# A change to a kernel

A Trainium2 kernel in raw Bass for eight cores. Each change is traced through the code before it is run; then its result is given, and at the end why.

## The inputs

From the reference program:

~~~python
D_MODEL = 1024
BATCH = 16
SEQ = 2048
DEPTH = 1
CTX_LEN = 256
GRID_W = 64
D_FOURIER = 512
N_FOURIER_GROUPS = 4
FOURIER_GROUP = D_FOURIER // N_FOURIER_GROUPS
D_RET = 512
N_RET_HEADS = 4
RET_HEAD_DIM = D_RET // N_RET_HEADS
D_MIX = D_FOURIER + D_RET
IN_SPLITS = (D_FOURIER, 2 * D_FOURIER, 2 * D_FOURIER + D_RET,
             2 * D_FOURIER + 2 * D_RET, 2 * D_FOURIER + 3 * D_RET)
D_IN = 2 * D_FOURIER + 4 * D_RET
RET_CHUNK = 128
ROPE_BASE = 10000.0
QK_SCALE = RET_HEAD_DIM ** -0.5
EPS = 1e-6
def setup_inputs(seed: int = 0) -> dict:
    key = jax.random.key(seed)
    ks = jax.random.split(key, 16)
    n = jax.random.normal
    base_gamma = 1.0 - 2.0 ** (-5.0 - np.arange(N_RET_HEADS, dtype=np.float32))
    base_logit = jnp.asarray(np.log(base_gamma / (1.0 - base_gamma)), jnp.float32)
    return {
        "x": n(ks[0], (BATCH, SEQ, D_MODEL), jnp.float32),
        "c": n(ks[1], (BATCH, D_MODEL), jnp.float32),
        "ctx": n(ks[2], (BATCH, CTX_LEN, D_MODEL), jnp.float32),
        "c_ctx": n(ks[3], (D_MODEL,), jnp.float32),
        "w_ada": n(ks[4], (DEPTH, D_MODEL, 3 * D_MODEL), jnp.float32) * (0.5 * D_MODEL ** -0.5),
        "b_ada": n(ks[5], (DEPTH, 3 * D_MODEL), jnp.float32) * 0.01,
        "g_pre": 1.0 + 0.02 * n(ks[6], (DEPTH, D_MODEL), jnp.float32),
        "g_post": 1.0 + 0.02 * n(ks[7], (DEPTH, D_MODEL), jnp.float32),
        "w_in": n(ks[8], (DEPTH, D_MODEL, D_IN), jnp.float32) * D_MODEL ** -0.5,
        "w_fourier": n(ks[9], (DEPTH, N_FOURIER_GROUPS, FOURIER_GROUP, FOURIER_GROUP), jnp.float32) * FOURIER_GROUP ** -0.5,
        "decay_logit": base_logit[None, None, :] + 0.05 * n(ks[10], (DEPTH, 2, N_RET_HEADS), jnp.float32),
        "ret_gn_gain": 1.0 + 0.02 * n(ks[11], (DEPTH, D_RET), jnp.float32),
        "w_out": n(ks[12], (DEPTH, D_MIX, D_MODEL), jnp.float32) * D_MIX ** -0.5,
    }
~~~

## The kernel

This version passes the check below. Parts that the changes do not touch are left out, as marked.

~~~python
import numpy as np
from contextlib import ExitStack
import concourse.bass as bass
import concourse.mybir as mybir
from concourse.bass_utils import run_bass_kernel_spmd
F32 = mybir.dt.float32
BF16 = mybir.dt.bfloat16
I32 = mybir.dt.int32
ALU = mybir.AluOpType
ACTF = mybir.ActivationFunctionType
N_CORES = 8
NB = 2
L = 2048
D = 1024
LC = 256
NT = L // 128
QK_SCALE = 128.0 ** -0.5
EPS = 1e-6
TOT = 205 * 1024
def host_consts():
    c = {}
    c["c_ident"] = np.eye(128, dtype=np.float32)
# ... lines 23 to 33 left out
    K = np.zeros((16, 4, 2, 2, 16, 4))
# ... lines 35 to 39 left out
    KE = np.zeros((16, 4, 2, 2, 16))
# ... lines 41 to 54 left out
    COS = np.concatenate([cosr, cosc], axis=1)
    SIN = np.concatenate([-sinr, -sinc, sinr, sinc], axis=1)
# ... lines 57 to 69 left out
    c["c_qn"] = np.tile(np.concatenate([m + 1, 128 - m])[None, :], (128, 1)).astype(np.float32)
    return c
def head_columns():
    d = np.arange(128).reshape(2, 2, 32).transpose(1, 0, 2).reshape(128)
    cols = [np.arange(1024)]
    for h in range(4):
        for i, order in ((0, d), (1, d), (2, np.arange(128)), (3, np.arange(128))):
            cols.append(1024 + 512 * i + 128 * h + order)
    return np.concatenate(cols)
CONST_SHAPES = {"c_ident": [128, 128], "c_R1": [128, 2048], "c_M": [128, 288], "c_CS": [128, 256],
                "c_cos": [128, 1024], "c_sin": [128, 2048], "c_pn": [128, 256], "c_idx": [128, 8],
                "c_qn": [128, 256]}
class Sems:
    def __init__(self, nc, stack, counted):
        self.nc, self.stack, self.counted = nc, stack, counted
        self.handle, self.total, self.value = {}, {}, {}
    def sem(self, name):
        if name not in self.handle:
            self.handle[name] = self.stack.enter_context(self.nc.semaphore("s_" + name))
            self.total[name] = 0
        return self.handle[name]
    def up(self, *event, by=1):
        h = self.sem(event[0])
        self.total[event[0]] += by
        assert event not in self.value, event
        self.value[event] = self.total[event[0]]
        return h
    def at(self, event):
        return 1 if self.counted is None else self.counted[event]
class Queue:
    def __init__(self, e, s):
        self.e, self.s, self.had = e, s, {}
    def wait_ge(self, *events):
        for event in events:
            if event is None:
                continue
            h, v = self.s.sem(event[0]), self.s.at(event)
            if self.had.get(event[0], 0) < v:
                self.had[event[0]] = v
                self.e.wait_ge(h, v)
class Banks:
    def __init__(self):
        self.freed_by = {}
    def take(self, k, *event):
        was = self.freed_by.get(k)
        self.freed_by[k] = event
        return was
class Ring:
    def __init__(self, *banks):
        self.banks, self.n = banks, 0
    def next(self):
        self.n += 1
        return self.banks[self.n % len(self.banks)]
class Mem:
    def __init__(self, nc, st):
        def din(name, shape):
            return nc.dram_tensor(name, shape, F32, kind="ExternalInput").ap()
# ... lines 127 to 140 left out
        self.out = nc.dram_tensor("out", [NB, L, D], F32, kind="ExternalOutput").ap()
        self.gg_scr = nc.dram_tensor("gg_scr", [NB, D], F32).ap()
        R = st.enter_context(nc.sbuf_tensor("R", [128, TOT // 2], BF16))
        self.R, self.R32, self.RI = R, R.bitcast(F32), R.bitcast(I32)
        self.PS = st.enter_context(nc.psum_tensor("ps", [128, 4096], F32))
        PSB = self.PS.bitcast(BF16)
        self.ps = [self.PS[:, 512 * i:512 * i + 512] for i in range(8)]
# ... lines 148 to 150 left out
        take = self.take
# ... lines 152 to 179 left out
        self.ssq, self.sd, self.rs, self.oss, self.osd, self.ors = [[v32(take(8), 2) for _ in range(2)]
                                                                    for _ in range(6)]
# ... lines 182 to 189 left out
        self.hTc = v16(o_mix, 4096).rearrange("p (k n) -> p k n", k=8)
        self.ck = v16(o_mix + 8192, 1024).rearrange("p (b s t d) -> p b s t d", b=2, s=2, t=2)
        self.cv = v16(o_mix + 10240, 512).rearrange("p (b t e) -> p b t e", b=2, t=2)
        self.tmpD = [v32(o_mix + 8192 + 512 * i, 128) for i in range(4)]
        self.tmpQ = v32(o_mix + 10240, 1024).rearrange("p (h s n) -> p h s n", h=4, s=2)
# ... lines 195 to 204 left out
        self.DT = v16(o_DT, 512).rearrange("p (h n) -> p h n", h=4)
        self.QD = v16(o_QD, 1024).rearrange("p (h s n) -> p h s n", h=4, s=2)
        self.qn = v32(o_qn, 256)
        self.R1 = v16(o_R1, 2048).rearrange("p (r c) -> p r c", r=16)
# ... lines 209 to 225 left out
        self.shT = v32(o_shT, 24).rearrange("p (k r) -> p k r", k=8)
        self.S0 = v32(o_S0, 2048).rearrange("p (b h s e) -> p b h s e", b=2, h=4, s=2)
        self.GG = [v32(o_S0 + b * 4096, 1024) for b in range(NB)]
        o = P0
        self.U = [v16(o + 1024 * i, 512) for i in range(2)]
        self.X = [v16(o + 24576 + 1024 * i, 512) for i in range(4)]
# ... lines 232 to 240 left out
        self.S = v16(take(8192), 4096).rearrange("p (s c e) -> p s c e", s=2, c=16)
        self.PT = v16(take(4096), 2048).rearrange("p (c n) -> p c n", c=16)
        self.O = self.PT
        self.st = [[v32(take(512), 128) for _ in range(2)] for _ in range(2)]
        self.bn = v32(take(16 * 6 * 4), 96).rearrange("p (c s) -> p c s", c=16)
# ... lines 246 to 251 left out
        self.junk = v16(o + 55808, 1024)
        self.y = [v32(o + d, 1024) for d in (2048, 6144, 28672, 32768, 36864, 40960, 45056, 49152)]
        self.xr = [v32(o_WINR + 4096 * i, 1024) for i in range(4)] + [v32(o + d, 1024) for d in (10240, 14336, 18432)]
    def take(self, nbytes):
        o = self.off
        self.off += (nbytes + 63) // 64 * 64
        return o
    def v16(self, o, n):
        return self.R[:, o // 2: o // 2 + n]
    def v32(self, o, n):
        return self.R32[:, o // 4: o // 4 + n]
    def vi(self, o, n):
        return self.RI[:, o // 4: o // 4 + n]
    def small(self, n):
        o = self.take(4 * n)
        return self.v32(o, n), self.vi(o, n)
    def W(self, ic, c0, c1):
        if c1 <= 1024:
            return self.WINF[:, ic, c0:c1]
        h = (c0 - 1024) // 512
        return self.WINR[h][:, ic, c0 - 1024 - 512 * h:c1 - 1024 - 512 * h]
GROUP_OF_X = [0, 1, 3, 4]
CTX_GROUP = 2
def sp_program(q, s, M):
    dma = q.e.dma_start
    for out, in_ in ((M.cT, M.cT_d), (M.pn, M.cd["c_pn"]), (M.idx, M.cd["c_idx"]),
                     (M.dl, M.dl_d.partition_broadcast(128)), (M.bT, M.bT_d),
                     (M.gpre, M.gpre_d), (M.gn, M.gn_d), (M.qn, M.cd["c_qn"])):
        dma(out=out, in_=in_).then_inc(s.up("small", s.total.get("small", 0), by=16), 16)
    for u in range(20):
        g, t = u // 4, u % 4
        if u == 4:
            q.wait_ge(("wada5",))
        if u >= 8:
            q.wait_ge(("xn0", u - 8))
        src = M.ctx[t // 2, t % 2 * 128:(t % 2 + 1) * 128, :]
        if g != CTX_GROUP:
            n = 4 * GROUP_OF_X.index(g) + t
            src = M.x[0, n * 128:(n + 1) * 128, :]
        dma(out=M.xa[u % 8], in_=src).then_inc(s.up("xa%d" % (u % 8), u, by=16), 16)
    q.wait_ge(("xn0", 19))
    dma(out=M.gg_row[0:2, :], in_=M.bgate_d.partition_broadcast(2)).then_inc(s.up("gvec", 0, by=16), 16)
    dma(out=M.gp_row[0:2, :], in_=M.gpost_d.partition_broadcast(2)).then_inc(s.up("gvec", 1, by=16), 16)
    q.wait_ge(("rgate", 0, 1, 0))
    dma(out=M.out[0], in_=M.x[0]).then_inc(s.up("xcopy", by=16), 16)
    q.wait_ge(("gg", 1))
    dma(out=M.gg_scr, in_=M.gg_row[0:2, :]).then_inc(s.up("ggw", by=16), 16)
    def shuffle(b, r):
        if r == 0:
            q.wait_ge(("score", b, 3, 3), ("QD", b, 3, 3))
        q.wait_ge(("X", b, r))
        dma(out=M.Xs[0][8 * r:8 * r + 8, :, :], in_=M.X[r % 4][0:64, :]).then_inc(s.up("shuf%d" % (r % 4), b, r, 0, by=16), 16)
        dma(out=M.Xs[1][8 * r:8 * r + 8, :, :], in_=M.X[r % 4][64:128, :]).then_inc(s.up("shuf%d" % (r % 4), b, r, by=16), 16)
    def load_GG(b):
        q.wait_ge(("ggw",), ("state0", b, 3, 0), ("state1", b, 3, 15), ("S0c", b, 3))
        dma(out=M.GG[b], in_=M.gg_scr[b].partition_broadcast(128)).then_inc(s.up("ggr", b, by=16), 16)
    def load_xb(t):
        if t < 3:
            q.wait_ge(("out", 0, 3, 0))
        elif t == 3:
            for r in range(12, 16):
                q.wait_ge(("shuf%d" % (r % 4), 0, r))
        else:
            q.wait_ge(("xn", t - 4))
        dma(out=M.xb[t % 4], in_=M.x[1, t * 128:(t + 1) * 128, :]).then_inc(s.up("xb%d" % (t % 4), t, by=16), 16)
# ... lines 317 to 325 left out
    def load_xr(t):
        if t < 4:
            q.wait_ge(("rgate", 1, 1, 3))
        elif t < 7:
            q.wait_ge(("out", 1, 3, 0))
        else:
            q.wait_ge(("yx", t - 7))
        dma(out=M.xr[t % 7], in_=M.x[1, t * 128:(t + 1) * 128, :]).then_inc(s.up("xr%d" % (t % 7), t, by=16), 16)
# ... lines 334 to 349 left out
def pool_program(q, s, M):
# ... lines 351 to 353 left out
    def load_head(b, h):
        dma(out=M.WINR[h], in_=win_v[:, :, 1024 + 512 * h:1536 + 512 * h]).then_inc(s.up("winr%d" % h, b, by=16), 16)
# ... lines 356 to 359 left out
    for out, in_ in ((M.COS, M.cd["c_cos"].rearrange("p (t d) -> p t d", t=NT)),
                     (M.SIN, M.cd["c_sin"].rearrange("p (t d) -> p t d", t=NT)), (M.Mbf, M.cd["c_M"]),
                     (M.CSbf, M.cd["c_CS"]), (M.wfbf, M.wf_d.rearrange("g c d -> c g d"))):
        dma(out=out, in_=in_).then_inc(s.up("const", s.total.get("const", 0), by=16), 16)
    def loads(b, h, sd, p):
        if b == 0 and (h, sd, p) == (0, 0, 1):
            load_head(0, 1)
            q.wait_ge(("xn0", 15))
            dma(out=M.WADG, in_=wada_v[:, :, 2048:3072]).then_inc(s.up("wadg", by=16), 16)
            load_head(0, 2)
        if b == 0 and (h, sd, p) == (1, 0, 0):
            load_head(0, 3)
            dma(out=M.R1, in_=M.cd["c_R1"].rearrange("p (r c) -> p r c", r=16)).then_inc(s.up("r1", by=16), 16)
        if b == 0 and (h, sd, p) == (2, 0, 0):
            q.wait_ge(("ggp", 1))
            dma(out=M.WINF, in_=win_v[:, :, 0:1024]).then_inc(s.up("winf", by=16), 16)
# ... lines 376 to 378 left out
    for b in range(NB):
        def start(h):
            if (b, h) == (1, 0):
                q.wait_ge(("oy6", 0, 14), ("oy7", 0, 15))
            elif h:
                q.wait_ge(("out", b, h - 1, 0))
            q.wait_ge(("S0", h))
            e.tensor_copy(out=M.S[:, 0, 0, :], in_=M.S0[:, b, h, 0, :])
            e.tensor_copy(out=M.S[:, 1, 15, :], in_=M.S0[:, b, h, 1, :]).then_inc(s.up("S0c", b, h), 1)
        def ST(h, sd, p):
            if sd == 0 and p == 0:
                start(h)
            for c, to in scan_steps(sd, p):
                q.wait_ge(("state%d" % sd, b, h, c))
                e.tensor_copy(out=M.S[:, sd, to, :], in_=M.st[sd][c % 2]).then_inc(s.up("cast%d" % sd, b, h, to), 1)
            loads(b, h, sd, p)
        retention_order(b, ST=ST)
        if b == 0:
            q.wait_ge(("xcopy",))
# ... lines 398 to 404 left out
def pe_program(q, s, M):
    e, bank, ring = q.e, Banks(), Ring(2, 3)
    ps, psb, W = M.ps, M.psb, M.W
    def ada():
        q.wait_ge(("siluT",))
        q.wait_ge(bank.take(0, "ada"))
        for k in range(8):
            q.wait_ge(("wada%d" % k,))
            for jc in range(16):
                ins = e.matmul(ps[0][:, k * 48 + jc * 3:k * 48 + jc * 3 + 3], M.WADA[:, k, jc * 128:(jc + 1) * 128],
                               M.siluT[:, k * 3:k * 3 + 3], start=True, stop=True)
        ins.then_inc(s.up("adaP"), 1)
    def fourier(b):
        def fgate(k):
            g, tg, pg = k // 4, k % 4, 2 + k % 2
            q.wait_ge(bank.take(pg, "sf", b, k))
            for ic in range(8):
                ins = e.matmul(ps[pg][:, :], W(ic, 512 + g * 128, 512 + (g + 1) * 128),
                               M.hT[:, ic, tg * 512:(tg + 1) * 512], start=ic == 0, stop=ic == 7)
            ins.then_inc(s.up("fgate", b, k), 1)
        def E():
            for r in range(12, 16):
                q.wait_ge(("shuf%d" % (r % 4), b, r))
            q.wait_ge(bank.take(0, "YE", b))
            for g in range(4):
                ins = e.matmul(ps[0][:, g * 32:(g + 1) * 32], M.Xs[0][:, 0, g * 128:(g + 1) * 128], M.Mbf[:, 256:288],
                               start=True, stop=True)
            ins.then_inc(s.up("Ep", b), 1)
        def S2(g):
            for kq in range(4):
                q.wait_ge(bank.take(4 + kq, "Y", b, g, kq))
                for kk in range(4):
                    k, c0 = kq * 4 + kk, 0 if kq or kk else 128
                    ins = e.matmul(ps[4 + kq][:, kk * 128:(kk + 1) * 128],
                                   M.Xs[k // 8][:, k % 8, g * 128:(g + 1) * 128], M.Mbf[:, c0:c0 + 128],
                                   start=True, stop=True)
                ins.then_inc(s.up("S2", b, g, kq), 1)
        def G(g, n):
            q.wait_ge(("Y", b, g, 3), ("YE", b), ("AB", 3))
            q.wait_ge(bank.take(n % 2, "G", b, g, n))
            q0, mir = 8 * (G_PARTS[n] % 2), G_PARTS[n] // 2
            e.matmul(ps[n % 2][:, :], M.ABm[:, g, 0, :], M.Yt[g][:, 0, q0:q0 + 8, mir:mir + 64],
                     start=True, stop=False)
            e.matmul(ps[n % 2][:, :], M.ABm[:, g, 1 + mir, :], M.Yt[g][:, 1, q0:q0 + 8, mir:mir + 64],
                     start=False, stop=True).then_inc(s.up("Gp", b, g, n), 1)
        fourier_order(fgate=fgate, E=E, S2=S2, G=G)
    def retention(b):
        def XT(u):
            g, t = u // 4, u % 4
            if u == 0:
                q.wait_ge(("ident",))
            if t == 0:
                for k in range(4):
                    q.wait_ge(bank.take(4 + k, "h%d" % (k % 2), g, 2 * k + 1))
            q.wait_ge(("xn0", u))
            for ic in range(8):
                ins = e.transpose(out=psb[4 + ic // 2][:, ic % 2 * 512 + t * 128:ic % 2 * 512 + t * 128 + 128],
                                  in_=M.xn0[u % 2][:, ic * 128:(ic + 1) * 128], identity=M.ident)
            ins.then_inc(s.up("xT0", u), 1)
        def CP(h):
            q.wait_ge(("winr%d" % h, 0), ("h0", CTX_GROUP, 5), ("h1", CTX_GROUP, 7))
            for bb in range(NB):
                q.wait_ge(bank.take(bb, "cv", h))
                for t in range(2):
                    for ic in range(8):
                        ins = e.matmul(ps[bb][:, t * 256:(t + 1) * 256],
                                       M.hTc[:, ic, bb * 256 + t * 128:bb * 256 + (t + 1) * 128],
                                       W(ic, 1152 + h * 512, 1408 + h * 512), start=ic == 0, stop=ic == 7)
            ins.then_inc(s.up("ckv", h), 1)
        def S0(h):
            q.wait_ge(("ck", h), ("cv", h))
            k = ring.next()
            q.wait_ge(bank.take(k, "S0", h))
            for bb in range(NB):
                for sd in range(2):
                    c0 = (2 * bb + sd) * 128
                    for t in range(2):
                        ins = e.matmul(ps[k][:, c0:c0 + 128], M.ck[:, bb, sd, t, :], M.cv[:, bb, t, :],
                                       start=t == 0, stop=t == 1)
            ins.then_inc(s.up("S0p", h), 1)
        def AB():
            q.wait_ge(("const", 64))
            for half in range(2):
                q.wait_ge(bank.take(half, "AB", 2 * half + 1))
                for g in range(2 * half, 2 * half + 2):
                    for sc in range(2):
                        c0 = (g % 2) * 256 + sc * 128
                        ins = e.matmul(ps[half][:, c0:c0 + 128], M.CSbf[:, sc * 128:(sc + 1) * 128], M.wfbf[:, g, :],
                                       start=True, stop=True)
            ins.then_inc(s.up("ABp"), 1)
        def GT():
            q.wait_ge(("wadg",))
            for half in range(2):
                q.wait_ge(bank.take(half, "gg", half))
                for ic in range(8):
                    ins = e.matmul(ps[half][0:2, :], M.siluT[:, 3 * ic:3 * ic + 2],
                                   M.WADG[:, ic, half * 512:half * 512 + 512], start=ic == 0, stop=ic == 7)
                ins.then_inc(s.up("ggp", half), 1)
        def F(r):
            if r == 0:
                q.wait_ge(("winf",), ("r1",))
            if r < 16:
                q.wait_ge(bank.take(r % 2, "U", b, r))
                for ic in range(8):
                    ins = e.matmul(ps[r % 2][:, :], M.hT[:, ic, r:2048:16], W(ic, 0, 512), start=ic == 0, stop=ic == 7)
                ins.then_inc(s.up("fproj", b, r), 1)
            if r:
                q.wait_ge(("U", b, r - 1))
                k = ring.next()
                q.wait_ge(bank.take(k, "X", b, r - 1))
                e.matmul(ps[k][:, :], M.R1[:, r - 1, :], M.U[(r - 1) % 2], start=True, stop=True).then_inc(
                    s.up("st1", b, r - 1), 1)
        def P(h, t):
            if b:
                q.wait_ge(("hT", t // 4, 7), ("winr%d" % h, 1 if h >= 2 else 0))
            else:
                q.wait_ge(("h0", GROUP_OF_X[t // 4], 5), ("h1", GROUP_OF_X[t // 4], 7), ("winr%d" % h, 0))
            q.wait_ge(bank.take(t % 2, "qkv", b, h, t))
            for ic in range(8):
                ins = e.matmul(ps[t % 2][:, 0:384], M.hT[:, ic, t * 128:(t + 1) * 128],
                               W(ic, 1024 + h * 512, 1408 + h * 512), start=ic == 0, stop=ic == 7)
            ins.then_inc(s.up("proj", b, h, t), 1)
        def RG(h, tg):
            q.wait_ge(bank.take(tg % 2, "sg", b, h, tg))
            for ic in range(8):
                ins = e.matmul(ps[tg % 2][:, :], W(ic, 1408 + h * 512, 1536 + h * 512),
                               M.hT[:, ic, tg * 512:(tg + 1) * 512], start=ic == 0, stop=ic == 7)
            ins.then_inc(s.up("rgate", b, h, tg), 1)
        def X(h, p):
            q.wait_ge(("rot", b, h, p))
            k = ring.next()
            q.wait_ge(bank.take(k, "XT", b, h, p))
            for a in range(2):
                for c in range(4):
                    ins = e.transpose(out=psb[k][:, (a * 4 + c) * 128:(a * 4 + c + 1) * 128],
                                      in_=M.qkv[h % 2][:, 4 * p + c, a * 128:(a + 1) * 128], identity=M.ident)
            ins.then_inc(s.up("Xp", b, h, p), 1)
        def KV(h, sd, p):
            q.wait_ge(("KFB", b, h, p))
            k = ring.next()
            steps = scan_steps(sd, p)
            q.wait_ge(bank.take(k, "state%d" % sd, b, h, steps[-1][0]))
            for c, _ in steps:
                ins = e.matmul(ps[k][:, c % 4 * 128:(c % 4 + 1) * 128], M.qkv[h % 2][:, c, sd * 128:(sd + 1) * 128],
                               M.qkv[h % 2][:, c, 256:384], start=True, stop=True)
            ins.then_inc(s.up("KV%d" % sd, b, h, p), 1)
        def SC(h, p):
            q.wait_ge(("XT", b, h, p))
            k = ring.next()
            q.wait_ge(bank.take(k, "PT", b, h, p))
            for c in range(4):
                ins = e.matmul(ps[k][:, c * 128:(c + 1) * 128], M.QKT[:, p, 1, c, :], M.QKT[:, p, 0, c, :],
                               start=True, stop=True)
            ins.then_inc(s.up("score", b, h, p), 1)
        def O(h, p):
            q.wait_ge(("PT", b, h, p), ("QD", b, h, p), ("S0c", b, h))
            q.wait_ge(bank.take(4 + p, "On", b, h, p))
            for c in range(4 * p + 3, 4 * p - 1, -1):
                q.wait_ge(("cast0", b, h, c) if c else None, ("cast1", b, h, c) if c < 15 else None)
                o = ps[4 + p][:, c % 4 * 128:(c % 4 + 1) * 128]
                e.matmul(o, M.PT[:, c, :], M.qkv[h % 2][:, c, 256:384], start=True, stop=False)
                e.matmul(o, M.QFB[:, p, 0, c % 4, :], M.S[:, 0, c, :], start=False, stop=False)
                e.matmul(o, M.QFB[:, p, 1, c % 4, :], M.S[:, 1, c, :], start=False, stop=True).then_inc(
                    s.up("out", b, h, c), 1)
        def OTp(h, p):
            q.wait_ge(("On", b, h, p))
            k = ring.next()
            q.wait_ge(bank.take(k, "OT", b, h, p))
            for c in range(4):
                ins = e.transpose(out=psb[k][:, c * 128:(c + 1) * 128], in_=M.O[:, 4 * p + c, :], identity=M.ident)
            ins.then_inc(s.up("OTp", b, h, p), 1)
        retention_order(b, XT=XT, ADA=ada, CP=CP, S0=S0, AB=AB, GT=GT, F=F, P=P, RG=RG, X=X, KV=KV, SC=SC, O=O, OTp=OTp)
    def out(b):
        def OUT(t):
            k = t % 2 * 2 if b == 0 else t % 4 * 2
            if t == 0:
                q.wait_ge(("wout", b), ("OT", b, 3, 0))
            q.wait_ge(("G", b, 3, 1 if t < 8 else 3))
            for half in range(2):
                q.wait_ge(bank.take(k + half, "osq" if b == 0 else "yn", b, t))
                for kc in range(8):
                    ins = e.matmul(ps[k + half], M.mixT[:, kc, t * 128:(t + 1) * 128],
                                   M.WOUT[:, kc, half * 512:(half + 1) * 512], start=kc == 0, stop=kc == 7)
            ins.then_inc(s.up("oP", b, t), 1)
        def XT(t):
            if t % 4 == 0:
                for k in range(4):
                    q.wait_ge(bank.take(4 + k, "hT", t // 4, 2 * k + 1))
            q.wait_ge(("xn", t))
            for ic in range(8):
                ins = e.transpose(out=psb[4 + ic // 2][:, ic % 2 * 512 + t % 4 * 128:ic % 2 * 512 + t % 4 * 128 + 128],
                                  in_=M.xn[t % 2][:, ic * 128:(ic + 1) * 128], identity=M.ident)
            ins.then_inc(s.up("xT1", t), 1)
        out_order(b, OUT=OUT, XT=XT)
    for b in range(NB):
        retention(b)
        fourier(b)
        out(b)
def scan_steps(sd, p):
    if sd == 0:
        return [(c, c + 1) for c in range(4 * p, 4 * p + 4) if c < 15]
    return [(c, c - 1) for c in range(4 * p + 3, 4 * p - 1, -1) if c > 0]
EARLY = {6: [("R", 0)], 8: [("X", 0)], 10: [("QD", 0), ("R", 1), ("KV", 0, 0)], 11: [("ST", 0, 0)], 12: [("X", 1)],
         13: [("QD", 1), ("R", 2), ("KV", 0, 1)], 14: [("ST", 0, 1)], 15: [("X", 2)],
         16: [("QD", 2), ("KV", 0, 2), ("SC", 0)], 17: [("R", 3), ("PT", 0), ("ST", 0, 2)], 18: [("SC", 1)],
         19: [("X", 3), ("PT", 1)]}
LATE = {0: [("QD", 3), ("KV", 1, 3), ("SC", 2)], 1: [("ST", 1, 3), ("KV", 0, 3), ("PT", 2)],
        2: [("KV", 1, 2), ("ST", 0, 3)], 3: [("ST", 1, 2), ("SC", 3)],
        4: [("KV", 1, 1), ("PT", 3), ("O", 3)], 5: [("ST", 1, 1), ("BN", 3), ("KV", 1, 0), ("O", 2)], 6: [("ST", 1, 0), ("BN", 2)],
        7: [("O", 1)], 8: [("BN", 1), ("O", 0)], 9: [("BN", 0)], 10: [("T",)], 12: [("N", 3)],
        13: [("N", 2), ("OTp", 3)], 14: [("N", 1), ("OT", 3), ("OTp", 2)], 15: [("N", 0), ("OT", 2), ("OTp", 1)],
        16: [("OT", 1), ("OTp", 0)], 17: [("OT", 0)]}
CONTEXT = {7: [("CP",), ("CK",), ("CV",)], 9: [("S0",)]}
NORM = {0: (4,), 1: (5,), 2: (6,), 3: (7,), 4: (8, 9), 5: (10, 11), 6: (12, 13), 7: (14, 15), 8: (16,), 9: (17,),
        10: (18,), 11: (19,)}
def retention_order(b, **parts):
    def do(name, *args):
        if name in parts:
            parts[name](*args)
    def norm(u):
        do("SQ", u)
        if u % 2:
            do("RS", u // 2)
            for v in (u - 1, u):
                do("SCL", v)
                do("XT", v)
        if u == 3:
            do("ADA")
        if u % 4 == 3:
            do("EV", u // 4)
    if b == 0:
        for u in range(4):
            norm(u)
    for n in range(5):
        for i in range(20):
            if n < 4 and i < 16:
                do("P", n, i)
            elif n < 4:
                do("RG", n, i - 16)
            elif i <= 16:
                do("F", i)
            if n:
                for part in LATE.get(i, ()):
                    do(part[0], n - 1, *part[1:])
            if n < 4:
                for part in EARLY.get(i, ()):
                    do(part[0], n, *part[1:])
            if b == 0 and n < 4:
                for part in CONTEXT.get(i, ()):
                    do(part[0], n)
            if b == 0 and n == 0:
                for u in NORM.get(i, ()):
                    norm(u)
            if b == 0 and (n, i) == (1, 3):
                do("AB")
            if b == 0 and (n, i) == (2, 3):
                do("GT")
G_PARTS = (0, 3, 1, 2)
def fourier_order(**parts):
    def do(name, *args):
        if name in parts:
            parts[name](*args)
    for k in range(4):
        do("fgate", k)
    do("E")
    do("S2", 0)
    for g in range(4):
        if g < 3:
            do("S2", g + 1)
        for n in range(4):
            if g < 3:
                do("fgate", 4 * g + 4 + n)
            do("G", g, n)
def out_order(b, **parts):
    def do(name, *args):
        if name in parts:
            parts[name](*args)
    if b == 0:
        for t in range(2):
            do("SQ", t)
        do("RS", 0)
        for t in range(2):
            do("SC", t)
    for t in range(NT):
        do("OUT", t)
        if b == 0:
            do("XT", t)
            if t % 4 == 3:
                do("EV", t // 4)
            if t + 2 < NT:
                do("SQ", t + 2)
            if t % 2 and t + 2 < NT:
                do("RS", (t + 1) // 2)
        if t % 2:
            do("ORS", t // 2)
            if b == 0 and t + 2 < NT:
                do("SC", t + 1)
                do("SC", t + 2)
            do("YN", t - 1)
            do("YN", t)
def act_program(q, s, M):
    e = q.e
    ring = Ring(2, 3)
    ps, psb = M.ps, M.psb
    def act(out, in_, func, **kw):
        return e.activation(out=out, in_=in_, func=func, **kw)
    def fourier(b):
        def fgate(k):
            q.wait_ge(("fgate", b, k))
            act(M.mixT[:, k // 4, k % 4 * 512:(k % 4 + 1) * 512], ps[2 + k % 2][:, :],
                ACTF.Silu).then_inc(s.up("sf", b, k), 1)
        def E():
            q.wait_ge(("Ep", b))
            for g in range(4):
                act(M.Yt[g][:, :, :, 64], ps[0][:, g * 32:(g + 1) * 32].rearrange("p (s q) -> p s q", s=2),
                    ACTF.Copy).then_inc(s.up("YE", b) if g == 3 else s.up("YE_", b, g), 1)
        def S2(g):
            for kq in range(4):
                q.wait_ge(("S2", b, g, kq))
                act(M.Yt[g].rearrange("p s q j -> p (s q) j")[:, :, kq * 16:(kq + 1) * 16].rearrange(
                        "p a (k j) -> p a k j", k=4),
                    ps[4 + kq].rearrange("p (k a j) -> p a k j", k=4, a=32), ACTF.Copy).then_inc(
                        s.up("Y", b, g, kq), 1)
        fourier_order(fgate=fgate, E=E, S2=S2)
    def retention(b):
        def SQ(u):
            q.wait_ge(("xa%d" % (u % 8), u))
            if u:
                q.wait_ge(("ssq0", u - 1))
            if u >= 4:
                q.wait_ge(("sd0", u // 2 - 2))
            act(M.junk0, M.xa[u % 8], ACTF.Square, scale=1.0 / 32,
                accum_out=M.ssq[u // 2 % 2][:, u % 2:u % 2 + 1]).then_inc(s.up("ssq0", u), 1)
        def RS(k):
            q.wait_ge(("ssq0", 2 * k + 1), ("eps",), ("rs0", k - 2) if k >= 2 else None)
            act(M.sd[k % 2], M.ssq[k % 2], ACTF.Sqrt, bias=M.eps).then_inc(s.up("sd0", k), 1)
        def EV(g):
            q.wait_ge(("xT0", 4 * g + 3), ("aff",))
            dst, c0, row = (M.hTc, 0, 2) if g == CTX_GROUP else (M.hT, GROUP_OF_X.index(g) * 512, 0)
            for ic in (0, 1, 4, 5):
                act(dst[:, ic, c0:c0 + 512], psb[4 + ic // 2][:, ic % 2 * 512:ic % 2 * 512 + 512], ACTF.Identity,
                    scale=M.aT[:, ic, row:row + 1], bias=M.shT[:, ic, row:row + 1]).then_inc(s.up("h0", g, ic), 1)
        def CV(h):
            q.wait_ge(("ck", h), ("S0p", h - 1) if h else None)
            for bb in range(NB):
                ins = act(M.cv[:, bb, :, :], ps[bb].rearrange("p (t i e) -> p t i e", t=2, i=2)[:, :, 1, :], ACTF.Copy)
            ins.then_inc(s.up("cv", h), 1)
        def S0(h):
            q.wait_ge(("S0p", h))
            act(M.S0[:, :, h, :, :], ps[ring.next()].rearrange("p (b s e) -> p b s e", b=2, s=2),
                ACTF.Copy).then_inc(s.up("S0", h), 1)
        def AB():
            q.wait_ge(("ABp",))
            for g in range(4):
                c0 = (g % 2) * 256
                act(M.ABm[:, g, 0:2, :], ps[g // 2][:, c0:c0 + 256].rearrange("p (s d) -> p s d", s=2), ACTF.Copy)
                act(M.ABm[:, g, 2, :], ps[g // 2][:, c0 + 128:c0 + 256], ACTF.Copy, scale=-1.0).then_inc(s.up("AB", g), 1)
        def F(r):
            if r:
                q.wait_ge(("st1", b, r - 1))
                if r > 4:
                    q.wait_ge(("shuf%d" % ((r - 1) % 4), b, r - 5))
                act(M.X[(r - 1) % 4], ps[ring.next()][:, :], ACTF.Copy).then_inc(s.up("X", b, r - 1), 1)
        def P(h, t):
            if t == 0:
                if h >= 2:
                    q.wait_ge(("out", b, h - 2, 0))
                elif h == 0 and b:
                    q.wait_ge(("oy0", 0, 8), ("oy1", 0, 9))
            q.wait_ge(("proj", b, h, t))
            act(M.qkv[h % 2][:, t, :], ps[t % 2][:, 0:384], ACTF.Copy).then_inc(s.up("qkv", b, h, t), 1)
        def RG(h, tg):
            q.wait_ge(("rgate", b, h, tg))
            if (b, h) == (0, 3):
                q.wait_ge(("ggw",))
            act(M.mixT[:, 4 + h, tg * 512:(tg + 1) * 512], ps[tg % 2][:, :], ACTF.Silu).then_inc(
                s.up("sg", b, h, tg), 1)
        def X(h, p):
            q.wait_ge(("Xp", b, h, p))
            if h:
                q.wait_ge(("score", b, h - 1, p), ("QD", b, h - 1, p))
            elif b:
                q.wait_ge(("oy%d" % (2 + p // 2), 0, 10 + p // 2))
            k = ring.next()
            act(M.QKT[:, p, :, :, :], psb[k].rearrange("p (a c n) -> p a c n", a=2, c=4), ACTF.Copy).then_inc(
                s.up("XT", b, h, p), 1)
            piece = M.qkv[h % 2][:, 4 * p:4 * p + 4, :]
            act(piece[:, :, 0:128], piece[:, :, 128:256], ACTF.Copy, scale=M.kq[:, 16 + h:17 + h])
            act(piece[:, :, 128:256], piece[:, :, 128:256], ACTF.Copy, scale=M.kq[:, 4 + h:5 + h]).then_inc(
                s.up("KFB", b, h, p), 1)
        def T(h):
            q.wait_ge(("var", b, h))
            act(M.rtA[0], M.rvar[0], ACTF.Sqrt).then_inc(s.up("gsd", b, h), 1)
        def N(h, p):
            q.wait_ge(("nb", b, h))
            for c in range(4 * p, 4 * p + 4):
                ins = act(M.O[:, c, :], ps[4 + p][:, c % 4 * 128:(c % 4 + 1) * 128], ACTF.Identity,
                          scale=M.rrs[0][:, c:c + 1], bias=M.nb[0][:, c:c + 1])
            ins.then_inc(s.up("On", b, h, p), 1)
        def used(*_):
            ring.next()
        retention_order(b, SQ=SQ, RS=RS, EV=EV, CV=CV, S0=S0, AB=AB, F=F, P=P, RG=RG, X=X, T=T, N=N, KV=used, SC=used, OTp=used)
    def out(b):
        def OUT(t):
            k = t % 2 * 2 if b == 0 else t % 4 * 2
            both = M.PS[:, 512 * k:512 * k + 1024]
            if b == 0:
                if t >= 8:
                    q.wait_ge(("oy%d" % (t % 8), 0, t - 8))
                q.wait_ge(("oP", b, t))
                act(M.y[t % 8], both, ACTF.Copy).then_inc(s.up("oc", t), 1)
            q.wait_ge(("oP", b, t))
            if t >= 4:
                q.wait_ge(("osd", b, t // 2 - 2))
            if t and b:
                q.wait_ge(("osq", 1, t - 1))
            act(M.junk if b else both, both, ACTF.Square, scale=1.0 / 32, accum_out=M.oss[t // 2 % 2][:, t % 2:t % 2 + 1]).then_inc(
                s.up("osq", b, t), 1)
        def ORS(k):
            q.wait_ge(("osq", b, 2 * k + 1), ("ors", b, k - 2) if k >= 2 else None)
            act(M.osd[k % 2], M.oss[k % 2], ACTF.Sqrt, bias=M.eps).then_inc(s.up("osd", b, k), 1)
        def SQ(t):
            q.wait_ge(("xb%d" % (t % 4), t))
            if t:
                q.wait_ge(("ssq1", t - 1))
            if t >= 4:
                q.wait_ge(("sd1", t // 2 - 2))
            act(M.junk, M.xb[t % 4], ACTF.Square, scale=1.0 / 32,
                accum_out=M.ssq[t // 2 % 2][:, t % 2:t % 2 + 1]).then_inc(s.up("ssq1", t), 1)
        def RS(k):
            q.wait_ge(("ssq1", 2 * k + 1), ("rs1", k - 2) if k >= 2 else None)
            act(M.sd[k % 2], M.ssq[k % 2], ACTF.Sqrt, bias=M.eps).then_inc(s.up("sd1", k), 1)
        out_order(b, OUT=OUT, ORS=ORS, SQ=SQ, RS=RS)
    q.wait_ge(("small", 112))
    act(M.siluT, M.cT, ACTF.Silu).then_inc(s.up("siluT"), 1)
    act(M.e1, M.dl, ACTF.Exp, scale=-1.0).then_inc(s.up("e1"), 1)
    q.wait_ge(("e1",))
    act(M.spl, M.e1, ACTF.Ln, bias=1.0).then_inc(s.up("spl"), 1)
    q.wait_ge(("lg",))
    act(M.gC, M.lg, ACTF.Exp, scale=128.0)
    for h in range(4):
        for sd in range(2):
            act(M.tmpQ[:, h, sd, :], M.qn[:, sd * 128:(sd + 1) * 128], ACTF.Exp, scale=M.lg[:, 4 * sd + h:4 * sd + h + 1])
    for i, (lo, ic) in enumerate([(0, 4), (4, 1), (0, 2), (4, 3), (0, 0), (4, 5)]):
        ins = act(M.kq[:, 4 * i:4 * i + 4], M.lg[:, lo:lo + 4], ACTF.Exp, scale=M.idx[:, ic:ic + 1])
# ... lines 850 to 857 left out
def dve_program(q, s, M):
    e = q.e
    ring = Ring(2, 3)
    ps, psb = M.ps, M.psb
    step = [0]
    def tt(out, in0, in1, op):
        return e.tensor_tensor(out=out, in0=in0, in1=in1, op=op)
    def ts(out, in0, s1, s2, op0, op1=None):
        if op1 is None:
            return e.tensor_scalar(out=out, in0=in0, scalar1=s1, scalar2=None, op0=op0)
        return e.tensor_scalar(out=out, in0=in0, scalar1=s1, scalar2=s2, op0=op0, op1=op1)
    def stt(out, in0, sc, in1, op0, op1):
        return e.scalar_tensor_tensor(out=out, in0=in0, scalar=sc, in1=in1, op0=op0, op1=op1)
    def chain(ins):
        step[0] += 1
        ins.then_inc(s.up("chain", step[0]), 1)
        q.wait_ge(("chain", step[0]))
    def fourier(b):
        def G(g, n):
            q.wait_ge(("Gp", b, g, n), ("sf", b, g * 4 + 3))
            toks = M.mixT[:, g, :].rearrange("p (q j) -> p q j", q=16)
            lp, z = G_PARTS[n], ps[n % 2].rearrange("p (q j) -> p q j", q=8)
            if lp < 2:
                o = toks[:, 8 * lp:8 * lp + 8, 0:64]
            else:
                o = toks[:, 8 * (3 - lp):8 * (3 - lp) + 8, 64:128]
                z = z[:, ::-1, ::-1]
            tt(o, z, o, ALU.mult).then_inc(s.up("G", b, g, n), 1)
        fourier_order(G=G)
    def retention(b):
        def RS(k):
            q.wait_ge(("sd0", k))
            e.reciprocal(out=M.rs[k % 2], in_=M.sd[k % 2]).then_inc(s.up("rs0", k), 1)
        def SCL(u):
            q.wait_ge(("rs0", u // 2))
            if u >= 2:
                q.wait_ge(("xT0", u - 2))
            ts(M.xn0[u % 2], M.xa[u % 8], M.rs[u // 2 % 2][:, u % 2:u % 2 + 1], None, ALU.mult).then_inc(
                s.up("xn0", u), 1)
        def ADA():
            q.wait_ge(("adaP",), ("small", 112))
            chain(e.tensor_reduce(out=M.adaT, in_=ps[0][:, 0:384].rearrange("p (k j) -> p j k", k=8), op=ALU.add,
                                  axis=mybir.AxisListType.X))
            ada3 = M.adaT.rearrange("p (j r) -> p j r", j=16)
            tt(M.shT, ada3[:, 0:8, :], M.bT[:, 0:8].unsqueeze(2).to_broadcast([128, 8, 3]), ALU.add).then_inc(
                s.up("ada"), 1)
            chain(tt(M.aT, ada3[:, 8:16, :], M.bT[:, 8:16].unsqueeze(2).to_broadcast([128, 8, 3]), ALU.add))
            stt(M.aT, M.aT, 1.0, M.gpre.unsqueeze(2).to_broadcast([128, 8, 3]), ALU.add, ALU.mult).then_inc(
                s.up("aff"), 1)
        def EV(g):
            q.wait_ge(("xT0", 4 * g + 3), ("aff",))
            dst, c0, row = (M.hTc, 0, 2) if g == CTX_GROUP else (M.hT, GROUP_OF_X.index(g) * 512, 0)
            for ic in (2, 3, 6, 7):
                ts(dst[:, ic, c0:c0 + 512], psb[4 + ic // 2][:, ic % 2 * 512:ic % 2 * 512 + 512],
                   M.aT[:, ic, row:row + 1], M.shT[:, ic, row:row + 1], ALU.mult, ALU.add).then_inc(s.up("h1", g, ic), 1)
        def CK(h):
            q.wait_ge(("ckv", h), ("S0p", h - 1) if h else None)
            for bb in range(NB):
                k = ps[bb].rearrange("p (t i d) -> p t i d", t=2, i=2)[:, :, 0, :]
                for sd in range(2):
                    decay = M.kq[:, 4 * sd + h:4 * sd + h + 17:16].unsqueeze(2).to_broadcast([128, 2, 128])
                    ins = tt(M.ck[:, bb, sd, :, :], k, decay, ALU.mult)
            ins.then_inc(s.up("ck", h), 1)
        def GT():
            q.wait_ge(("gvec", 1))
            for half in range(2):
                q.wait_ge(("ggp", half))
                row, gp = [r[0:2, half * 512:half * 512 + 512] for r in (M.gg_row, M.gp_row)]
                chain(tt(row, ps[half][0:2, :], row, ALU.add))
                tt(row, row, gp, ALU.mult).then_inc(s.up("gg", half), 1)
        def F(r):
            if r < 16:
                q.wait_ge(("fproj", b, r), ("st1", b, r - 2) if r >= 2 else None)
                ts(M.U[r % 2], ps[r % 2][:, :], 1.0, None, ALU.mult).then_inc(s.up("U", b, r), 1)
            if r:
                ring.next()
        def R(h, p):
            piece = M.qkv[h % 2][:, 4 * p:4 * p + 4, 0:256]
            cos, sin = M.COS[:, 4 * p:4 * p + 4, :], M.SIN[:, 4 * p:4 * p + 4, :]
            q.wait_ge(("qkv", b, h, 4 * p + 3), ("const", 64))
# ... lines 938 to 946 left out
            tt(piece, M.t1.rearrange("p (t d) -> p t d", t=4), M.t2.rearrange("p (t d) -> p t d", t=4),
               ALU.add).then_inc(s.up("rot", b, h, p), 1)
        def QD(h, p):
            q.wait_ge(("XT", b, h, p))
            if h:
                q.wait_ge(("out", b, h - 1, 4 * p))
            elif b:
                q.wait_ge(("oy%d" % (4 + p // 2), 0, 12 + p // 2))
            tt(M.QFB[:, p, :, :, :].rearrange("p s c n -> p s (c n)"),
               M.QKT[:, p, 0:1, :, :].rearrange("p a c n -> p a (c n)").to_broadcast([128, 2, 512]),
               M.QD[:, h, :, :].unsqueeze(2).to_broadcast([128, 2, 4, 128]), ALU.mult).then_inc(
                   s.up("QD", b, h, p), 1)
        def ST(h, sd, p):
            q.wait_ge(("KV%d" % sd, b, h, p))
            for c, to in scan_steps(sd, p):
                first = c == (15 if sd else 0)
                k = banks["KV", h, sd, p]
                if first:
                    was = M.S0[:, b, h, sd, :]
                    q.wait_ge(("S0", h))
                else:
                    was = M.st[sd][1 - c % 2]
# ... lines 969 to 973 left out
                stt(M.st[sd][c % 2], was, M.gC[:, 4 * sd + h:4 * sd + h + 1], ps[k][:, c % 4 * 128:(c % 4 + 1) * 128],
                    ALU.mult, ALU.add).then_inc(s.up("state%d" % sd, b, h, c), 1)
        def PT(h, p):
            q.wait_ge(("score", b, h, p))
            if h:
                q.wait_ge(("OTp", b, h - 1, p))
            tt(M.PT[:, 4 * p:4 * p + 4, :], ps[banks["SC", h, p]].rearrange("p (c n) -> p c n", c=4),
               M.DT[:, h:h + 1, :].to_broadcast([128, 4, 128]), ALU.mult).then_inc(s.up("PT", b, h, p), 1)
        def BN(h, p):
            q.wait_ge(("out", b, h, 4 * p))
            for c in range(4 * p + 3, 4 * p - 1, -1):
                e.bn_stats(out=M.bn[:, c, :], in_=ps[4 + p][:, c % 4 * 128:(c % 4 + 1) * 128]).then_inc(
                    s.up("bn", b, h, c), 1)
# ... lines 987 to 991 left out
                q.wait_ge(("On", b, h - 1, 0))
            tt(m, bn[:, :, 1], bn[:, :, 4], ALU.add)
            chain(tt(tA, bn[:, :, 1], bn[:, :, 4], ALU.subtract))
            tt(tA, tA, tA, ALU.mult)
            chain(tt(tB, bn[:, :, 2], bn[:, :, 5], ALU.add))
            chain(ts(tB, tB, 1.0 / 128, EPS, ALU.mult, ALU.add))
            stt(var, tA, 0.25, tB, ALU.mult, ALU.add).then_inc(s.up("var", b, h), 1)
            ts(m, m, 0.5, None, ALU.mult)
            q.wait_ge(("var", b, h), ("gsd", b, h))
            chain(e.reciprocal(out=rs, in_=M.rtA[0]))
            stt(nb, m, -1.0, rs, ALU.mult, ALU.mult).then_inc(s.up("nb", b, h), 1)
        def OT(h, p):
            q.wait_ge(("OTp", b, h, p), ("sg", b, h, p))
            o = M.mixT[:, 4 + h, p * 512:(p + 1) * 512]
            stt(o, psb[banks["OTp", h, p]][:, 0:512], M.gn[:, h:h + 1], o, ALU.mult, ALU.mult).then_inc(
                s.up("OT", b, h, p), 1)
        banks = {}
        def bank_of(name):
            def note(*key):
                banks[(name, *key)] = ring.next()
            return note
        retention_order(b, RS=RS, SCL=SCL, ADA=ADA, EV=EV, CK=CK, S0=bank_of("S0"), GT=GT, F=F, R=R, X=bank_of("X"), QD=QD, KV=bank_of("KV"), ST=ST, SC=bank_of("SC"), PT=PT, BN=BN, T=T,
                        OTp=bank_of("OTp"), OT=OT)
    def out(b):
        def RS(k):
            q.wait_ge(("sd1", k))
            e.reciprocal(out=M.rs[k % 2], in_=M.sd[k % 2]).then_inc(s.up("rs1", k), 1)
        def SC(t):
            q.wait_ge(("rs1", t // 2))
            if t >= 2:
                q.wait_ge(("xT1", t - 2))
            ts(M.xn[t % 2], M.xb[t % 4], M.rs[t // 2 % 2][:, t % 2:t % 2 + 1], None, ALU.mult).then_inc(
                s.up("xn", t), 1)
        def EV(g):
            q.wait_ge(("xT1", 4 * g + 3))
            for ic in range(8):
                ts(M.hT[:, ic, g * 512:(g + 1) * 512], psb[4 + ic // 2][:, ic % 2 * 512:ic % 2 * 512 + 512],
                   M.aT[:, ic, 1:2], M.shT[:, ic, 1:2], ALU.mult, ALU.add).then_inc(s.up("hT", g, ic), 1)
        def ORS(k):
            q.wait_ge(("osd", b, k))
            e.reciprocal(out=M.ors[k % 2], in_=M.osd[k % 2]).then_inc(s.up("ors", b, k), 1)
        def YN(t):
            y, r = M.y[t % 8], M.ors[t // 2 % 2][:, t % 2:t % 2 + 1]
            q.wait_ge(("ors", b, t // 2), ("ggr", b))
            if b == 0:
                stt(y, y, r, M.GG[b], ALU.mult, ALU.mult).then_inc(s.up("yn", 0, t), 1)
                return
            if t >= 8:
                q.wait_ge(("oz%d" % (t % 8), t - 8))
            k = t % 4 * 2
            stt(y, M.PS[:, 512 * k:512 * k + 1024], r, M.GG[b], ALU.mult, ALU.mult).then_inc(s.up("yn", 1, t), 1)
            q.wait_ge(("yn", 1, t), ("xr%d" % (t % 7), t))
            tt(y, y, M.xr[t % 7], ALU.add).then_inc(s.up("yx", t), 1)
        out_order(b, RS=RS, SC=SC, EV=EV, ORS=ORS, YN=YN)
    e.memset(M.eps, EPS).then_inc(s.up("eps"), 1)
    q.wait_ge(("spl",))
# ... lines 1048 to 1053 left out
    q.wait_ge(("kq",))
    ts(M.QD, M.tmpQ, QK_SCALE, None, ALU.mult)
    for h in range(4):
        q.wait_ge(("expD", h))
# ... lines 1058 to 1062 left out
def emit(counted):
    nc = bass.Bass("TRN2", target_bir_lowering=False)
    st = ExitStack()
    M = Mem(nc, st)
# ... lines 1067 to 1069 left out
        def _(eng):
            pe_program(Queue(eng, s), s, M)
        @block.scalar
        def _(eng):
            act_program(Queue(eng, s), s, M)
        @block.vector
        def _(eng):
            dve_program(Queue(eng, s), s, M)
        @block.gpsimd
        def _(eng):
            pool_program(Queue(eng, s), s, M)
        @block.sync
        def _(eng):
            sp_program(Queue(eng, s), s, M)
    st.close()
    return nc, s.value
def build_program():
    return emit(emit(None)[1])[0]
_CACHE = {}
# ... lines 1089 to 1118 left out
~~~

## The check

Each version is built for the chip and then run in the instruction-level simulator with its race detector on. The run must end, and the outputs must be finite and agree with the reference within bounds. A version can fail by a data race, a semaphore race, a deadlock, NaN or inf, wrong values, a read of memory that it has not written, or a refusal by the build. The simulator fills memory that was never written with NaN and refuses most reads of bytes that still belong to an earlier tile.

## Change 1, to the kernel above

~~~diff
--- before.py
+++ after.py
@@ -270,8 +270,8 @@
             return self.WINF[:, ic, c0:c1]
         h = (c0 - 1024) // 512
         return self.WINR[h][:, ic, c0 - 1024 - 512 * h:c1 - 1024 - 512 * h]
-GROUP_OF_X = [0, 1, 3, 4]
-CTX_GROUP = 2
+GROUP_OF_X = [0, 1, 2, 4]
+CTX_GROUP = 3
 def sp_program(q, s, M):
     dma = q.e.dma_start
     for out, in_ in ((M.cT, M.cT_d), (M.pn, M.cd["c_pn"]), (M.idx, M.cd["c_idx"]),
@@ -280,8 +280,8 @@
         dma(out=out, in_=in_).then_inc(s.up("small", s.total.get("small", 0), by=16), 16)
     for u in range(20):
         g, t = u // 4, u % 4
-        if u == 4:
-            q.wait_ge(("wada5",))
+        if u == 8:
+            q.wait_ge(("wada7",))
         if u >= 8:
             q.wait_ge(("xn0", u - 8))
         src = M.ctx[t // 2, t % 2 * 128:(t % 2 + 1) * 128, :]
@@ -464,22 +464,21 @@
         def CP(h):
             q.wait_ge(("winr%d" % h, 0), ("h0", CTX_GROUP, 5), ("h1", CTX_GROUP, 7))
             for bb in range(NB):
-                q.wait_ge(bank.take(bb, "cv", h))
+                q.wait_ge(bank.take(6 + bb, "cv", h))
                 for t in range(2):
                     for ic in range(8):
-                        ins = e.matmul(ps[bb][:, t * 256:(t + 1) * 256],
+                        ins = e.matmul(ps[6 + bb][:, t * 256:(t + 1) * 256],
                                        M.hTc[:, ic, bb * 256 + t * 128:bb * 256 + (t + 1) * 128],
                                        W(ic, 1152 + h * 512, 1408 + h * 512), start=ic == 0, stop=ic == 7)
             ins.then_inc(s.up("ckv", h), 1)
         def S0(h):
             q.wait_ge(("ck", h), ("cv", h))
-            k = ring.next()
-            q.wait_ge(bank.take(k, "S0", h))
+            q.wait_ge(bank.take(5, "S0", h))
             for bb in range(NB):
                 for sd in range(2):
                     c0 = (2 * bb + sd) * 128
                     for t in range(2):
-                        ins = e.matmul(ps[k][:, c0:c0 + 128], M.ck[:, bb, sd, t, :], M.cv[:, bb, t, :],
+                        ins = e.matmul(ps[5][:, c0:c0 + 128], M.ck[:, bb, sd, t, :], M.cv[:, bb, t, :],
                                        start=t == 0, stop=t == 1)
             ins.then_inc(s.up("S0p", h), 1)
         def AB():
@@ -614,9 +613,10 @@
         7: [("O", 1)], 8: [("BN", 1), ("O", 0)], 9: [("BN", 0)], 10: [("T",)], 12: [("N", 3)],
         13: [("N", 2), ("OTp", 3)], 14: [("N", 1), ("OT", 3), ("OTp", 2)], 15: [("N", 0), ("OT", 2), ("OTp", 1)],
         16: [("OT", 1), ("OTp", 0)], 17: [("OT", 0)]}
-CONTEXT = {7: [("CP",), ("CK",), ("CV",)], 9: [("S0",)]}
-NORM = {0: (4,), 1: (5,), 2: (6,), 3: (7,), 4: (8, 9), 5: (10, 11), 6: (12, 13), 7: (14, 15), 8: (16,), 9: (17,),
-        10: (18,), 11: (19,)}
+FIRST = {8: [("CP",)], 9: [("CK",), ("CV",)], 10: [("S0",)]}
+CONTEXT = {16: [("CP",)], 17: [("CK",)], 18: [("CV",)], 19: [("S0",)]}
+NORM = {0: (8,), 1: (9,), 2: (10,), 3: (11,), 4: (12,), 5: (13,), 6: (14,), 7: (15,), 8: (16,), 9: (17,), 10: (18,),
+        11: (19,)}
 def retention_order(b, **parts):
     def do(name, *args):
         if name in parts:
@@ -633,7 +633,7 @@
         if u % 4 == 3:
             do("EV", u // 4)
     if b == 0:
-        for u in range(4):
+        for u in range(8):
             norm(u)
     for n in range(5):
         for i in range(20):
@@ -649,10 +649,12 @@
             if n < 4:
                 for part in EARLY.get(i, ()):
                     do(part[0], n, *part[1:])
-            if b == 0 and n < 4:
+            if b == 0 and n < 3:
                 for part in CONTEXT.get(i, ()):
-                    do(part[0], n)
+                    do(part[0], n + 1)
             if b == 0 and n == 0:
+                for part in FIRST.get(i, ()):
+                    do(part[0], 0)
                 for u in NORM.get(i, ()):
                     norm(u)
             if b == 0 and (n, i) == (1, 3):
@@ -747,11 +749,11 @@
         def CV(h):
             q.wait_ge(("ck", h), ("S0p", h - 1) if h else None)
             for bb in range(NB):
-                ins = act(M.cv[:, bb, :, :], ps[bb].rearrange("p (t i e) -> p t i e", t=2, i=2)[:, :, 1, :], ACTF.Copy)
+                ins = act(M.cv[:, bb, :, :], ps[6 + bb].rearrange("p (t i e) -> p t i e", t=2, i=2)[:, :, 1, :], ACTF.Copy)
             ins.then_inc(s.up("cv", h), 1)
         def S0(h):
             q.wait_ge(("S0p", h))
-            act(M.S0[:, :, h, :, :], ps[ring.next()].rearrange("p (b s e) -> p b s e", b=2, s=2),
+            act(M.S0[:, :, h, :, :], ps[5].rearrange("p (b s e) -> p b s e", b=2, s=2),
                 ACTF.Copy).then_inc(s.up("S0", h), 1)
         def AB():
             q.wait_ge(("ABp",))
@@ -913,7 +915,7 @@
         def CK(h):
             q.wait_ge(("ckv", h), ("S0p", h - 1) if h else None)
             for bb in range(NB):
-                k = ps[bb].rearrange("p (t i d) -> p t i d", t=2, i=2)[:, :, 0, :]
+                k = ps[6 + bb].rearrange("p (t i d) -> p t i d", t=2, i=2)[:, :, 0, :]
                 for sd in range(2):
                     decay = M.kq[:, 4 * sd + h:4 * sd + h + 17:16].unsqueeze(2).to_broadcast([128, 2, 128])
                     ins = tt(M.ck[:, bb, sd, :, :], k, decay, ALU.mult)
@@ -1010,7 +1012,7 @@
             def note(*key):
                 banks[(name, *key)] = ring.next()
             return note
-        retention_order(b, RS=RS, SCL=SCL, ADA=ADA, EV=EV, CK=CK, S0=bank_of("S0"), GT=GT, F=F, R=R, X=bank_of("X"), QD=QD, KV=bank_of("KV"), ST=ST, SC=bank_of("SC"), PT=PT, BN=BN, T=T,
+        retention_order(b, RS=RS, SCL=SCL, ADA=ADA, EV=EV, CK=CK, GT=GT, F=F, R=R, X=bank_of("X"), QD=QD, KV=bank_of("KV"), ST=ST, SC=bank_of("SC"), PT=PT, BN=BN, T=T,
                         OTp=bank_of("OTp"), OT=OT)
     def out(b):
         def RS(k):
~~~

### Trace

1. The diff in order.
 - `GROUP_OF_X = [0, 1, 2, 4]`, `CTX_GROUP = 3`: context tokens become units u=12..15; x chunk 2 becomes u=8..11. Touches `hT`, `hTc`, semaphores `h0`, `h1`.
 - `sp_program`: the gate on `wada5` at u=4 becomes a gate on `wada7` at u=8. Touches `xa`.
 - PE `CP`: banks 0 and 1 become 6 and 7, taken with `("cv", h)`.
 - PE `S0`: a ring bank becomes bank 5, taken with `("S0", h)`.
 - Tables: new `FIRST` for head 0 (CP at 8, CK and CV at 9, S0 at 10); `CONTEXT` now serves n+1 at 16..19; `NORM` issues one unit per step from u=8.
 - `retention_order`: the prologue runs 8 units instead of 4; `FIRST` runs before `NORM` within a step.
 - ACT `CV`, `S0` and DVE `CK`: banks 6+bb and 5.
 - DVE: `S0=bank_of("S0")` removed from the parts.

2. Group renumbering. `sp_program` uses `src = M.ctx[...]` when `g == CTX_GROUP`: u=12 gives t=0, rows 0..127 of context 0; u=15 gives context 1, rows 128..255. For u=16, `GROUP_OF_X.index(4)` is 3, so n=12. Both EV functions use the same index, so u=8..11 land in `hT` columns 1024..1535. P(0,8) waits on group 2 and P(0,12) on group 4. Source and destination agree; this closes.

3. The changed SP gate. Do `xa` buffers overlap the `WADA` loads that were gated? The layout and the wada loads lie partly in left-out lines of `__init__` and `pool_program`. It cannot be decided here. Among the printed lines, PE `ada` itself waits on each `wada%d` before reading, so the matmul operands stay guarded.

4. Ring parity. PE `S0` no longer calls `ring.next()`, ACT `S0` uses `ps[5]`, and the DVE loses its note. All three rings drop the same four calls. Does the new position disturb another ring user? KV, SC, X, F and OTp call on all three engines in the same `retention_order`, so counts agree. This closes.

5. Prologue. `norm(u)` does XT for u-1 and u when u is odd, and EV when u%4==3. After eight units EV(0) and EV(1) are issued, ADA at u=3 comes before EV(0), and XT(4) takes banks 4..7 against `("h0",0,1)`, `("h1",0,3)`, `("h0",0,5)`, `("h1",0,7)`. PE's ADA precedes the aff-dependent evacuation. No circle: this closes.

6. Steps n=0, i=0..7. Units 8..15 run: EV(2) at i=3, EV(3), the context, at i=7. P(0,4..7) needs group 1, already issued. XT(12) at i=5 takes banks 4..7 against group 2 events, and leaves freed_by 4=`("h0",3,1)`, 5=`("h1",3,3)`, 6=`("h0",3,5)`, 7=`("h1",3,7)`.

7. Step i=8. PE: P(0,8), X(0,0), then CP(0). CP waits on `("h0",3,5)` and `("h1",3,7)`, both issued by EV(3), and takes banks 6 and 7, leaving `("cv",0)` there. Then `norm(16)`: an even unit, only SQ on ACT. This step completes.

8. Step i=9. PE: P(0,9); FIRST gives PE no part; then `norm(17)` issues XT(16) and XT(17). In XT(16), t=0, so
 `q.wait_ge(bank.take(4 + k, "h%d" % (k % 2), g, 2 * k + 1))`
 waits on banks 4 and 5 for group 3 (done), and on 6 and 7 for `("cv",0)`. Could `cv` wait on PE? DVE CK(0) waits only on `ckv` from i=8, ACT CV(0) on `ck`; both come before `norm(17)` in their orders, so XT(16) gets through. CV waits for CK, so the DVE read of banks 6 and 7 is covered too. After XT(16), freed_by[5] = `("h1",4,3)`.

9. Step i=10. The order inside the step is P, EARLY, then
 `for part in FIRST.get(i, ()):`
 and only afterwards `NORM`, which at i=10 is u=18 and at i=11 u=19. PE therefore reaches S0(0) after XT(16), XT(17) and before XT(18), XT(19). Its line is
 `q.wait_ge(bank.take(5, "S0", h))`.
 What event does it get? It gets `("h1",4,3)`, the evacuation of the group 4 transposes, of which only t=0 and t=1 have been issued.

10. Is that wait elided by `had`? DVE raises `h1` once for each of ic 2, 3, 6, 7 per group, so `("h1",3,7)` is 16 and `("h1",4,3)` is 18. The largest value PE has waited for is 16, from CP. P(0,9) and P(0,10) ask for group 2, value 12. Since 16 < 18, `self.e.wait_ge(h, v)` is emitted with 18.

11. Who raises `h1` to 18? Only EV(4) on DVE, second instruction. It begins with
 `q.wait_ge(("xT0", 4 * g + 3), ("aff",))`,
 which for g=4 is `("xT0",19)`, value 20. That increment is on PE's XT(19), reached in `norm(19)` at i=11, behind S0(0) in PE's program. PE is at its own wait for 18; xT0 stands at 18, from units 0..17. The stream is in order: the Trainium skill gives TensorE only a pull-ahead of LDWEIGHTS past in-flight matmuls, with matmuls starting and completing in program order, and nothing that passes a semaphore wait. The circle is PE S0(0) → DVE EV(4) → PE XT(19) → after PE S0(0).

12. Can another path supply the event? `h1` is raised in no other printed line; ACT raises `h0`. The first counting pass only records totals, so it does not reorder anything. Timing does not matter: the circle holds on every schedule. DVE also needs S0(0) earlier, in `ST(0,0,0)` at i=11, which waits on `("S0",0)` before EV(4) is reached, closing a second way round the same circle.

13. The remaining places, later heads. CP(1) at n=0, i=16 takes bank 6 against `("cv",0)` replaced by `("h0",4,5)`, issued at i=11. S0(1) at n=0, i=19 would take bank 5 against `("S0",0)`. For n=1, banks 6 and 7 are held by `("On",0,0,2)` and `("On",0,0,3)`, whose N parts are at i=13 and 12, before i=16; bank 5 is released by N(0,1) at i=14, before i=19. O(1,3) at n=2, i=4 takes bank 7 against `("cv",2)`. These close. Only head 0 collides, since its S0 falls in the middle of a four-unit transpose group.

14. Weighing. Operands of CP, S0, CK and CV keep their shapes, and every reader moves to the same banks. The SP gate is undecided and only possible as a fault. The wait of S0(0) on bank 5 is certain: it asks for an evacuation whose transposes follow it on the same queue. The forecast is that PE, DVE and the engines behind them stop early in batch 0, head 0, before any output is compared.

Verdict before the run: it deadlocks (chance of passing: 2 in 100).

### Result

The version deadlocked.

~~~text
DeadlockException: Deadlock detected!
simulate(): machine quiescent with 5 timeline(s) still parked — deadlock:
  Core 0: ACT waits for PE, PE waits for DVE, DVE waits for ACT.
  Core 0: ACT is stuck at I-5334 (EventSemaphore, just before kernel.py:712): s_S0p (Sem126) is 0 and must be >= 1. PE I-515 (Matmult, kernel.py:481) would add 1, but comes 8 instructions after I-507, where PE is stuck; 3 more instructions would add to it.
  Core 0: PE is stuck at I-507 (EventSemaphore, just before kernel.py:481): s_h1 (Sem114) is 16 and must be >= 18. DVE I-6601 (TensorScalarPtr, kernel.py:870) would add 1, but comes 18 instructions after I-6583, where DVE is stuck; 3 more instructions would add to it.
  Core 0: DVE is stuck at I-6583 (EventSemaphore, just before kernel.py:872): s_S0 (Sem134) is 0 and must be >= 1. ACT I-5335 (Activation, kernel.py:712) would add 1, but comes 1 instruction after I-5334, where ACT is stuck; 3 more instructions would add to it.
  Core 0: PL is stuck at I-8479 (EventSemaphore, just before kernel.py:386): s_S0 (Sem134) is 0 and must be >= 1. ACT I-5335 (Activation, kernel.py:712) would add 1, but comes 1 instruction after I-5334, where ACT is stuck; 3 more instructions would add to it.
  Core 0: SP is stuck at I-9078 (EventSemaphore, just before kernel.py:293): s_xn0 (Sem101) is 18 and must be >= 20. DVE I-6597 (TensorScalarPtr, kernel.py:869) would add 1, but comes 14 instructions after I-6583, where DVE is stuck; 1 more instruction would add to it.
~~~

## Trying a fix

Steps 9 to 11 found this: I-507 is head 0's `S0`, whose bank 5 wait needs `s_h1` 18 while it stands at 16. The second way round, in step 12, parks DVE on `s_S0`. `S0` must precede XT(16), yet follow CK and CV.

~~~diff
--- before.py
+++ after.py
@@ -614,5 +614,5 @@
         13: [("N", 2), ("OTp", 3)], 14: [("N", 1), ("OT", 3), ("OTp", 2)], 15: [("N", 0), ("OT", 2), ("OTp", 1)],
         16: [("OT", 1), ("OTp", 0)], 17: [("OT", 0)]}
-FIRST = {8: [("CP",)], 9: [("CK",), ("CV",)], 10: [("S0",)]}
+FIRST = {8: [("CP",)], 9: [("CK",), ("CV",), ("S0",)]}
 CONTEXT = {16: [("CP",)], 17: [("CK",)], 18: [("CV",)], 19: [("S0",)]}
 NORM = {0: (8,), 1: (9,), 2: (10,), 3: (11,), 4: (12,), 5: (13,), 6: (14,), 7: (15,), 8: (16,), 9: (17,), 10: (18,),
~~~

In step 9 `FIRST` runs before `norm(17)`, so `S0` takes bank 5 against `("h1", 3, 3)`, count 14, already covered by 16. XT(16) then waits for `("S0", 0)`, whose ACT copy precedes `norm(17)`. CK and CV come before it and need only `ckv`. Later heads take bank 5 after complete groups. The remaining risk is a left-out overlap exposed by the relaxed `xa` gate. Chance of passing: 90 in 100.

The patched version passed the check.

The patched version passed, so the circle of waits is gone in the simulator; it was not run on a chip. The patch cures the fault and keeps the change's banks. It gives up one step between CV and S0 for head 0. In the forecast, "need only `ckv`" is false of CV, which also waits for `("ck", h)`. S0 "must precede XT(16)" only while it uses one of the banks that XT(16) takes, 4 to 7; a ring bank is another, untested, place.

## Why change 1 failed

The rule comes from the code: `bank.take(k, ...)` returns the event that `freed_by` recorded last for that bank, and each queue meets its waits in program order. So that event has to be reachable without any work behind the wait.

In the first kernel S0 used a ring bank, 2 or 3, which no XT took. A chip would hang as well: the Trainium skill lists unsatisfiable semaphore waits as a cause of hangs, and no engine can supply this count.

The trace in hindsight. The forecast of a deadlock was right. Steps 9 to 12 decided it, and they hold: the first three give the wait on bank 5 and its circle, and step 12 gives the second way round, which is the ring that the message prints.

Step 3 left the `wada7` gate undecided. The patched version keeps that gate and passed, which settles it for the check. The renumbered groups, the ring parity, the eight-unit prologue and the later heads of steps 2, 4, 5 and 13 are in that version too, and its pass agrees with what those steps concluded. One event differs there: head 1's S0 takes bank 5 against `("h1", 4, 3)`, since XT(16) now takes the bank after head 0's S0.

To carry over. When work moves onto a bank that another multi-part group also takes, find the event recorded for that bank at the new place in program order, and check that nothing leading to it, on any engine, needs work that stands behind the wait on the same queue.
